# A change to a kernel

A Trainium2 kernel in Tile. Each change is traced through the code before it is run; then its result is given, and at the end why.

## The inputs

From the reference program:

~~~python
D_MODEL = 1024
BATCH = 1
SEQ = 256
DEPTH = 2
PLE_DIM = 256
N_ATTN_HEADS = 4
ATTN_HALF_DIM = 64
ATTN_V_DIM = 2 * ATTN_HALF_DIM
ATTN_WIDTH = N_ATTN_HEADS * 2 * ATTN_HALF_DIM
N_RWKV_HEADS = 8
RWKV_HEAD_DIM = 64
RWKV_WIDTH = N_RWKV_HEADS * RWKV_HEAD_DIM
DECAY_LORA = 64
AAA_LORA = 64
GATE_LORA = 128
RWKV_COLS = 3 * RWKV_WIDTH + DECAY_LORA + AAA_LORA + GATE_LORA
N_BRANCHES = 2
IN_COLS = 3 * ATTN_WIDTH + RWKV_COLS + N_BRANCHES * D_MODEL
D_FF = -(-8 * D_MODEL // (3 * 256)) * 256
NUM_BUCKETS = 32
MAX_DISTANCE = 128
Q_BLOCK = 128
NORM_EPS = 1e-6
SUBLN_EPS = 1e-5
GN_EPS = 64e-5
kernel_name = "hybrid_diffattn_rwkv7_gated_block"
_drawn_inputs = setup_inputs
def setup_inputs(seed: int = 0) -> dict:
    key = jax.random.key(seed)
    ks = iter(jax.random.split(key, 40))
    nrm = lambda shape, scale: jax.random.normal(next(ks), shape, jnp.float32) * scale
    gain = lambda shape: 1.0 + nrm(shape, 0.02)
    L, D = DEPTH, D_MODEL
    return {
        "x": nrm((BATCH, SEQ, D), 1.0),
        "p": nrm((DEPTH, BATCH, SEQ, PLE_DIM), 1.0),
        "rel_bias": nrm((NUM_BUCKETS, N_ATTN_HEADS, 2), 0.5),
        "norm_mix": gain((L, D)),
        "w_in": nrm((L, D, IN_COLS), D ** -0.5),
        "lam_q1": nrm((L, ATTN_HALF_DIM), 0.1),
        "lam_k1": nrm((L, ATTN_HALF_DIM), 0.1),
        "lam_q2": nrm((L, ATTN_HALF_DIM), 0.1),
        "lam_k2": nrm((L, ATTN_HALF_DIM), 0.1),
        "attn_subln": gain((L, ATTN_V_DIM)),
        "rwkv_mu": jax.random.uniform(next(ks), (L, RWKV_COLS), jnp.float32, 0.0, 1.0),
        "rwkv_w0": jax.random.uniform(next(ks), (L, RWKV_WIDTH), jnp.float32, -6.0, -1.0),
        "rwkv_w2": nrm((L, DECAY_LORA, RWKV_WIDTH), 0.1 * DECAY_LORA ** -0.5),
        "rwkv_a0": nrm((L, RWKV_WIDTH), 0.5),
        "rwkv_a2": nrm((L, AAA_LORA, RWKV_WIDTH), 0.5 * AAA_LORA ** -0.5),
        "rwkv_g2": nrm((L, GATE_LORA, RWKV_WIDTH), GATE_LORA ** -0.5),
        "rwkv_kk": 0.85 + nrm((L, RWKV_WIDTH), 0.05),
        "rwkv_ka": 1.0 + nrm((L, RWKV_WIDTH), 0.05),
        "rwkv_rk": nrm((L, N_RWKV_HEADS, RWKV_HEAD_DIM), 0.1),
        "rwkv_lnx_w": gain((L, RWKV_WIDTH)),
        "rwkv_lnx_b": nrm((L, RWKV_WIDTH), 0.02),
        "w_out_attn": nrm((L, ATTN_WIDTH, D), ATTN_WIDTH ** -0.5),
        "w_out_rwkv": nrm((L, RWKV_WIDTH, D), RWKV_WIDTH ** -0.5),
        "w_out": nrm((L, D, D), D ** -0.5),
        "norm_ffn": gain((L, D)),
        "w_ffn_gate": nrm((L, D, D_FF), D ** -0.5),
        "w_ffn_up": nrm((L, D, D_FF), D ** -0.5),
        "w_ffn_down": nrm((L, D_FF, D), D_FF ** -0.5),
        "norm_ple": gain((L, D)),
        "w_ple": nrm((L, PLE_DIM, D), PLE_DIM ** -0.5),
        "w_ple_gate": nrm((L, D, D), D ** -0.5),
        "norm_final": gain((D,)),
    }
def setup_inputs(seed=0):
    import zlib
    import numpy as np
    out = dict(_drawn_inputs(seed))
    spreads = {}
    factors = {'attn_subln': 5.231,
     'rwkv_w2': 8.0,
     'rwkv_kk': 3.964,
     'rwkv_ka': 2.772,
     'rwkv_lnx_w': 7.861,
     'rwkv_lnx_b': 6.96,
     'norm_ffn': 3.266,
     'norm_ple': 8.0,
     'norm_final': 2.887}
    for name, (base, spread) in spreads.items():
        noise = np.random.default_rng([zlib.crc32(name.encode()), seed]).standard_normal(out[name].shape)
        drawn = base * np.exp(spread * noise) if base else spread * noise
        out[name] = __import__('jax').numpy.asarray(drawn.astype(out[name].dtype))
    for name, factor in factors.items():
        out[name] = (out[name] * factor).astype(out[name].dtype)
    return out
~~~

## The kernel

This version passes the check below. Parts that the changes do not touch are left out, as marked.

~~~python
import math
from contextlib import ExitStack
import numpy as np
import concourse.bass as bass
import concourse.tile as tile
from concourse import mybir
from concourse._compat import with_exitstack
F32 = mybir.dt.float32
F32R = mybir.dt.float32r
I32 = mybir.dt.int32
AF = mybir.ActivationFunctionType
ALU = mybir.AluOpType
AX = mybir.AxisListType
P = 128
D = 1024
T = 256
L = 2
KT = D // P
DFF = 2816
NF = DFF // P
BPC = 8
NSLOT = 27
LEAD = 2
NSTEP = (4, 7)
NSTEP0 = (7,)
NFIRST = (8, 4)
NWARM = 11
FP0 = dict(pre=1.29, g0=1.05, g=0.75, vt=0.39, rk=1.13, di=1.56, su=0.7, tr=0.36, q0=2.0, q1=1.6, z=0.95, w=1.15,
          w2=0.71, u=2.27, s=1.8, gn0=8.42, gn1=10.4, s8=1.06)
FP1 = dict(pre=1.29, g0=1.05, g=0.75, vt=0.39, rk=1.13, di=1.56, su=0.7, tr=0.36, q0=2.0, q1=1.6, z=0.95, w=1.15,
          w2=0.71, u=2.27, s=1.8, gn0=8.42, gn1=10.4, s8=1.06)
FP = (FP0, FP1)
C_NM, C_NF, C_NP, C_MU, C_A0, C_KK, C_KA, C_LW, C_LB, C_RK, C_SL, C_LAM = (
    0, 8, 16, 24, 38, 42, 46, 50, 54, 58, 62, 63)
NPAR = 67
K_ID, K_TRI, K_MG, K_IND, K_BO, K_ONE, K_P0, K_P1, K_TOP = (
    0, 128, 256, 384, 386, 514, 642, 643, 644)
NCST = 645
def w_in_order():
    rw = [12 + i for i in (12, 13, 4, 5, 6, 7, 0, 1, 2, 3, 8, 9, 10, 11)]
    return rw, list(range(0, 8)), list(range(26, 42))
@with_exitstack
def trunk(ctx: ExitStack, tc: tile.TileContext, x_in, p_in, ws, par, lora, cst, fin, relb, onehot, out):
    nc = tc.nc
    V, A, G, PE = nc.vector, nc.scalar, nc.gpsimd, nc.tensor
    cp = ctx.enter_context(tc.tile_pool(name="cp", bufs=1))
    wp = ctx.enter_context(tc.tile_pool(name="wp", bufs=3))
    sp = ctx.enter_context(tc.tile_pool(name="sp", bufs=NSLOT))
    tp = ctx.enter_context(tc.tile_pool(name="tp", bufs=2))
    ps = ctx.enter_context(tc.tile_pool(name="ps", bufs=3, space=bass.MemoryType.PSUM))
    dp = ctx.enter_context(tc.tile_pool(name="dp", bufs=1, space=bass.MemoryType.DRAM))
    uid = [0]
    def nm(s):
        uid[0] += 1
        return f"{s}_{uid[0]}"
    def slot(shape, dt=F32, s="s"):
        return sp.tile(shape, dt, tag="s", name=nm(s))
    def slot8(shape, dt=F32, s="s8"):
        return sp.tile(shape, dt, tag="s8", bufs=1, name=nm(s))
    def small(shape, dt=F32, tag="sm", bufs=8):
        return tp.tile(shape, dt, tag=tag, bufs=bufs, name=nm(tag))
    def psmm():
        return ps.tile([P, 512], F32, tag="mm", bufs=3, name=nm("mm"))
    def psax():
        return ps.tile([P, 512], F32, tag="ax", bufs=5, name=nm("ax"))
    nblk = ws.shape[1] // P
    class Stream:
        def __init__(self):
            self.pos, self.made = 0, []
        def load(self, cuts=None):
            lo = len(self.made) * BPC
            n = min(BPC, nblk - lo)
            cuts = cuts or (0, n)
            raw = wp.tile([P, BPC * P], F32, tag="raw", bufs=4, name=nm("raw"))
            wh = wp.tile([P, BPC * P], F32R, tag="wh", bufs=3, name=nm("wh"))
            wl = wp.tile([P, BPC * P], F32R, tag="wl", bufs=3, name=nm("wl"))
            for a, b in zip(cuts, cuts[1:]):
                nc.sync.dma_start(out=raw[:, a * P:b * P], in_=ws[:, (lo + a) * P:(lo + b) * P])
            self.made.append((wh, wl))
            return [(raw[:, a * P:b * P], wh[:, a * P:b * P], wl[:, a * P:b * P]) for a, b in zip(cuts, cuts[1:])]
        def part(self, raw, wh, wl):
            A.copy(wh, raw)
            V.tensor_sub(wl, raw, wh.bitcast(F32))
        def make(self):
            for piece in self.load():
                self.part(*piece)
        def take(self, n):
            c, o = divmod(self.pos, BPC)
            assert o + n <= BPC
            while len(self.made) <= min(c + LEAD, (nblk - 1) // BPC):
                self.make()
            wh, wl = self.made[c]
            self.pos += n
            return wh[:, o * P:(o + n) * P], wl[:, o * P:(o + n) * P]
    def three(dst, lh, ll, rh, rl, first, last, **kw):
        PE.matmul(dst, lh, rh, start=first, stop=False, **kw)
        PE.matmul(dst, lh, rl, start=False, stop=False, **kw)
        PE.matmul(dst, ll, rh, start=False, stop=last, **kw)
    def wide_g(st, src, nk, bank=psmm):
        pm = bank()
        k = 0
        while k < nk:
            n = min(nk - k, BPC - st.pos % BPC, 4)
            wh, wl = st.take(n)
            for i in range(n):
                PE.matmul(pm, wh[:, i * P:(i + 1) * P], src[k + i][2], start=k + i == 0, stop=False, skip_group_check=True)
            for i in range(n):
                PE.matmul(pm[:, 0:T], wl[:, i * P:(i + 1) * P], src[k + i][0], start=False, stop=k + i == nk - 1,
                          skip_group_check=True)
            k += n
            yield 0.33 * n
        return pm[:, 0:T], pm[:, T:2 * T]
    def product_g(dst, st, hs, nk):
        k = 0
        while k < nk:
            n = min(nk - k, BPC - st.pos % BPC, 4)
            wh, wl = st.take(n)
            for i in range(n):
                three(dst, wh[:, i * P:(i + 1) * P], wl[:, i * P:(i + 1) * P],
                      hs[k][0], hs[k][1], k == 0, k == nk - 1)
                k += 1
            yield 0.33 * n
    def by_token(dst, x, tb, wh, wl, first, last):
        tk = slice(tb * P, (tb + 1) * P)
        PE.matmul(dst, x[0][:, tk], wh, start=first, stop=False, skip_group_check=True)
        PE.matmul(dst, x[1][:, tk], wh, start=False, stop=False, skip_group_check=True)
        PE.matmul(dst, x[0][:, tk], wl, start=False, stop=last, skip_group_check=True)
    def product(dst, st, hs, nk):
        for _ in product_g(dst, st, hs, nk):
            pass
    def bank_g(st, src, nk):
        pm = psmm()
        for i in range(2):
            yield from product_g(pm[:, i * T:(i + 1) * T], st, src, nk)
        return pm.rearrange("p (a t) -> p a t", a=2)
    def banks(st, src, acc, nk, n=4, prep=None, steps=NSTEP):
        state = {"norm": inv_rms(acc)}
        def step():
            try:
                next(state["norm"])
            except StopIteration as e_:
                state["rs"], state["bc"] = e_.value
                state["norm"] = None
        def gen():
            return bank_g(st, src, nk)
# ... lines 146 to 159 left out
        def stats():
            while state["norm"] is not None:
                step()
            return state["rs"], state["bc"]
        return pair, gen, stats
    def run(g):
        while True:
            try:
                next(g)
            except StopIteration as e_:
                return e_.value
    xs = cp.tile([P, KT, T], F32, name="xs")
    pr = cp.tile([P, L, NPAR], F32, name="pr")
# ... lines 173 to 176 left out
    for _ in range(NWARM):
# ... lines 178 to 186 left out
    cs = cp.tile([P, NCST], F32, name="cs")
    nc.sync.dma_start(out=cs, in_=cst)
    ident = cs[:, K_ID:K_ID + P]
# ... lines 190 to 195 left out
        V.tensor_scalar(out=y, in0=x.bitcast(I32), scalar1=-0.5, scalar2=1595932665.0, op0=ALU.mult, op1=ALU.add)
# ... lines 197 to 199 left out
        V.scalar_tensor_tensor(out=u, in0=t, scalar=-0.703952253, in1=x, op0=ALU.mult, op1=ALU.mult)
        V.scalar_tensor_tensor(out=y1, in0=u, scalar=1.681914091, in1=y, op0=ALU.add, op1=ALU.mult)
# ... lines 202 to 205 left out
        V.scalar_tensor_tensor(out=u, in0=t, scalar=r, in1=x, op0=ALU.mult, op1=ALU.mult)
        V.scalar_tensor_tensor(out=q, in0=u, scalar=-1.25 / r, in1=u, op0=ALU.add, op1=ALU.mult)
        V.scalar_tensor_tensor(out=y2, in0=q, scalar=1.875, in1=y1, op0=ALU.add, op1=ALU.mult)
        return y2
    def pairs(s):
        return slot([P, 2, 2, T], F32R, s)
    def parts_of(t, i):
        return t[:, i, 0], t[:, i, 1], t[:, i].rearrange("p a t -> p (a t)")
    def scaled_parts(g8, first=KT):
        hs, acc, x2 = [], [None], []
        def more(n):
            for k in range(len(hs), min(n, KT)):
                one(k)
        def one(k):
            if k % 2 == 0:
                x2[:] = [pairs("x")]
            xh, xl, both = hs_ = parts_of(x2[0], k % 2)
            g = g8[:, k:k + 1]
            A.activation(xh, xs[:, k], AF.Copy, scale=g)
            V.scalar_tensor_tensor(out=xl, in0=xs[:, k], scalar=g, in1=xh.bitcast(F32), op0=ALU.mult, op1=ALU.subtract)
            hs.append(hs_)
            acc[0] = add_square(acc[0], k)
        more(first)
        return hs, acc, more
    def add_square(acc, k):
        sq = tp.tile([P, T], F32, tag="t1", bufs=3, name=nm("sq"))
        A.square(sq, xs[:, k])
        if acc is None:
            return sq
        a2 = tp.tile([P, T], F32, tag="acc", bufs=2, name=nm("acc"))
        V.tensor_add(a2, acc, sq)
        return a2
    def rms(acc):
        pt = psax()
        for tb in range(2):
            tc.keep_in_program_order(
                PE.matmul(pt[:, tb:tb + 1], acc[0][:, tb * P:(tb + 1) * P], ones[:, 0:1], start=True, stop=True))
        ms = small([P, 2])
        V.tensor_scalar(out=ms, in0=pt[:, 0:2], scalar1=1.0 / D, scalar2=1e-6, op0=ALU.mult, op1=ALU.add)
        return rsqrt(ms, 2, "rs")
    def inv_rms(acc):
        rs = rms(acc)
        R = tp.tile([P, 2, P], F32, tag="t1", bufs=3, name=nm("R"))
        G.tensor_copy(R, rs.unsqueeze(2).broadcast_to([P, 2, P]))
        yield 0.0
        pb = psax()
        for tb in range(2):
            PE.transpose(pb[:, tb * P:(tb + 1) * P], R[:, tb], ident)
        bc = tp.tile([P, T], F32, tag="bc", bufs=2, name=nm("bc"))
        V.tensor_copy(bc, pb[:, 0:T])
        return rs, bc
    def over2(bc):
        return bc.unsqueeze(1).broadcast_to([P, 2, T])
    def split(src, scale, hi, lo):
        A.activation(hi, src, AF.Copy, scale=scale)
        V.scalar_tensor_tensor(out=lo, in0=src, scalar=scale, in1=hi.bitcast(F32),
                               op0=ALU.mult, op1=ALU.subtract)
    bias = cp.tile([P, 8, T], F32, name="bias")
    def bias_load():
        rb = slot([33, 8], F32, "rb")
        oh = slot([33, 384], F32, "oh")
# ... lines 267 to 272 left out
        vd = dp.tile([8, 384], F32, name="vd")
        nc.sync.dma_start(out=vd, in_=vec)
        yield
        vr = dp.tile([P, 8, 384], F32, name="vr")
# ... lines 277 to 282 left out
    def layer(l):
        pl = pr[:, l]
        fp = FP[l]
        rw, at, gt = w_in_order()
# ... lines 287 to 289 left out
        hs, acc, more = scaled_parts(pl[:, C_NM:C_NM + KT], 1 if l == 0 else KT)
# ... lines 291 to 294 left out
        lo_sb = cp.tile([P, 3, 512], F32, name=nm("lora"), tag="lora")
        w2x, a2, g2 = lo_sb[0:65, 0], lo_sb[64:128, 1], lo_sb[:, 2]
        omu = small([P, 14], tag="omu", bufs=1)
        V.tensor_scalar(out=omu, in0=pl[:, C_MU:C_MU + 14], scalar1=-1.0, scalar2=1.0, op0=ALU.mult, op1=ALU.add)
# ... lines 299 to 301 left out
        V.tensor_scalar(out=oka, in0=pl[:, C_KA:C_KA + 4], scalar1=-0.5, scalar2=1.0, op0=ALU.mult, op1=ALU.add)
        zpair, zbank, stats = banks(st, hs, acc, KT, NFIRST[l], *((more, NSTEP0) if l == 0 else ()))
        early = {}
        half = [slice(0, 64), slice(64, 128)]
        zl = slot([P, 2, T], F32, "zl")
        zk = slot([P, 4, T], F32, "zk")
        zr = slot([P, 4, T], F32, "zr")
        zv = slot([P, 4, T], F32, "zv")
        qk = [slot([P, 4, T], F32, "q"), slot([P, 4, T], F32, "k")]
        vt = slot([P, 2, 512], F32, "vt")
# ... lines 312 to 315 left out
        def shift_bank(b):
# ... lines 317 to 330 left out
            zp = tp.tile([P, 2, T + 1], F32, tag="g2", bufs=3, name=nm("zp"))
            G.memset(zp[:, :, 0:1], 0.0)
            V.tensor_mul(zp[:, :, 1:T + 1], pm, over2(bc))
            for i in range(2):
                m = rw[2 * b + i] - 12
                zb = tp.tile([P, T], F32, tag="t1", bufs=3, name=nm("zb"))
# ... lines 337 to 342 left out
        def gate_bank(b):
            if b % 2 == 0:
                ta.append(slot([P, 4, T], F32, "ta"))
            pm = yield from zbank()
            d_ = ta[b // 2][:, 2 * (b % 2):2 * (b % 2) + 2]
            V.tensor_mul(d_, pm, over2(stats()[1]))
            A.activation(d_, d_, AF.Tanh, scale=0.5)
        oa = slot([P, 2, 4, P], F32, "oa")
        osum = small([P, 2, 4], tag="os", bufs=1)
        def attention_lambda():
            lp = small([P, 2], tag="lp", bufs=1)
            V.tensor_mul(lp, pl[:, C_LAM:C_LAM + 4:2], pl[:, C_LAM + 1:C_LAM + 4:2])
            plm = psax()
            PE.matmul(plm[:, 0:2], ones, lp, start=True, stop=True)
            le = small([P, 2], tag="le", bufs=1)
            A.activation(le, plm[:, 0:2], AF.Exp)
            lam = small([P, 1], tag="lam", bufs=1)
            V.scalar_tensor_tensor(out=lam, in0=le[:, 0:1], scalar=lam_init, in1=le[:, 1:2],
                                   op0=ALU.add, op1=ALU.subtract)
            return lam
        def scores(hd):
            e_ = tp.tile([P, 2, 384], F32, tag="e", bufs=1, name=nm("e"))
# ... lines 365 to 384 left out
            W_ = tp.tile([P, 384], F32, tag="aW", bufs=1, name=nm("W"))
# ... lines 386 to 390 left out
        def weighted(hd, W_):
# ... lines 392 to 394 left out
            WT = tp.tile([P, 384], F32, tag="WT", bufs=1, name=nm("WT"))
# ... lines 396 to 403 left out
            for tb in range(2):
                junk = tp.tile([P, P], F32, tag="acc", bufs=2, name=nm("junk"))
                A.activation(junk, pav[:, tb * P:(tb + 1) * P], AF.Square, accum_out=osum[:, tb, hd:hd + 1])
        def attention_norm():
            V.tensor_scalar(out=osum, in0=osum, scalar1=1.0 / P, scalar2=1e-5, op0=ALU.mult, op1=ALU.add)
            orr = rsqrt(osum.rearrange("p a b -> p (a b)"), 8)
            oa8 = oa.rearrange("p b h v -> p (b h) v")
            V.tensor_mul(oa8, oa8, orr.unsqueeze(2).broadcast_to([P, 8, P]))
        def attention_out():
            sl = small([P, 1], tag="sl", bufs=1)
            V.tensor_scalar_mul(sl, pl[:, C_SL:C_SL + 1], 1.0 - lam_init)
            for tb in range(2):
                pt = psax()
                for hd in range(4):
                    PE.transpose(pt[:, hd * P:(hd + 1) * P], oa[:, tb, hd], ident)
                tk = slice(tb * P, (tb + 1) * P)
                split(pt.rearrange("p (h t) -> p h t", h=4), sl, oh_[:, :, tk], ol_[:, :, tk])
                yield 0.5
        def branch_bank(g_, b, src):
            pm = yield from bank_g(st, src, 4)
            d_ = ta[g_ + b // 2][:, 2 * (b % 2):2 * (b % 2) + 2]
            V.scalar_tensor_tensor(out=d_, in0=d_, scalar=1.0, in1=pm, op0=ALU.add, op1=ALU.mult)
# ... lines 426 to 463 left out
        def advance():
            try:
                return next(main)
            except StopIteration:
                state["end"] = True
                return 1e9
        def need(b):
            while b not in done:
                advance()
        credit = [0.0]
        def fill(t):
            credit[0] += t
            while credit[0] > 0 and not state["end"]:
                w_ = advance()
                if w_ > 0:
                    credit[0] -= w_
# ... lines 480 to 483 left out
        sg = tp.tile([P, T], F32, tag="sg", bufs=1, name=nm("sg"))
        A.activation(sg, zl[:, 1], AF.Tanh, scale=0.5)
        V.tensor_scalar(out=sg, in0=sg, scalar1=0.5, scalar2=0.5, op0=ALU.mult, op1=ALU.add)
# ... lines 487 to 493 left out
        V.tensor_scalar(out=ld, in0=ld, scalar1=ce, scalar2=ce, op0=ALU.mult, op1=ALU.add)
        need(NFIRST[l] // 2)
        Pd = slot([P, 4, T], F32, "Pd")
        Pi = slot([P, 4, T], F32, "Pi")
        for jp in range(2):
            pc = psax()
            for jj in range(2):
                for tb in range(2):
                    j = 2 * jp + jj
                    PE.matmul(pc[:, jj * T + tb * P:jj * T + (tb + 1) * P],
                              ld[:, tb, j * P:(j + 1) * P], tri, start=True, stop=True)
            A.activation(Pd[:, 2 * jp:2 * jp + 2], pc.rearrange("p (j t) -> p j t", j=2), AF.Exp)
            A.activation(Pi[:, 2 * jp:2 * jp + 2], pc.rearrange("p (j t) -> p j t", j=2), AF.Exp, scale=-1.0)
        th = slot([P, 4, T], F32, "th")
        for jp in range(2):
            pa = psax()
            for jj in range(2):
                j = 2 * jp + jj
                PE.matmul(pa[:, jj * T:(jj + 1) * T], a2[:, j * P:(j + 1) * P], zl[64:128, 0], start=True, stop=True)
                A.activation(th[:, j], pa[:, jj * T:(jj + 1) * T], AF.Tanh, scale=0.5, bias=ha0[:, j:j + 1])
# ... lines 514 to 527 left out
        V.tensor_scalar(out=km, in0=pss[:, 0:16], scalar1=1e-24, scalar2=None, op0=ALU.max)
        ky = rsqrt(km, 16)
        KR = slot([P, 16, 64], F32, "KR")
        A.copy(KR, ky.unsqueeze(2).broadcast_to([P, 16, 64]))
        need(NFIRST[l] // 2 + 2)
        kn = slot([P, 4, T], F32, "kn")
        for jp in range(2):
            pb = psax()
            for jj in range(2):
                for tb in range(2):
                    o = ((2 * jp + jj) * 2 + tb) * 2
                    PE.transpose(pb[:, (jj * 2 + tb) * P:(jj * 2 + tb + 1) * P], KR[:, o:o + 2].rearrange("p a b -> p (a b)"),
                                 ident)
            V.tensor_mul(kn[:, 2 * jp:2 * jp + 2], kk[:, 2 * jp:2 * jp + 2], pb.rearrange("p (j t) -> p j t", j=2))
            fill(fp['pre'] * 0.6)
        kp = slot([P, 4, T], F32, "kp")
        V.tensor_mul(kp, zk, kq)
        fill(fp['pre'])
        def pt16(ap):
            return ap.rearrange("p j (c t) -> p (j c) t", c=4)
        RA = [[slot([P, 8, P], F32, "RA") for _ in range(2)] for _ in range(2)]
        NK = slot8([P, 16, 2, 64], F32, "NK")
        nb = slot([P, 4, T], F32, "nb")
        V.scalar_tensor_tensor(out=nb, in0=th, scalar=1.0, in1=kn, op0=ALU.add, op1=ALU.mult)
        fill(fp['pre'])
        V.scalar_tensor_tensor(out=NK[:, :, 0], in0=pt16(nb), scalar=-0.5, in1=pt16(Pi), op0=ALU.mult, op1=ALU.mult)
        fill(fp['pre'])
        V.tensor_mul(NK[:, :, 1], pt16(kp), pt16(Pi))
        fill(fp['pre'])
        for jp in range(2):
            js = slice(2 * jp, 2 * jp + 2)
            for e in range(2):
                h = half[e]
                ra = RA[e][jp]
                A.copy(ra[h, :, 0:1], pt16(kn[:, js])[h, :, 0:1])
                V.tensor_mul(ra[h, :, 1:64], pt16(kn[:, js])[h, :, 1:64], pt16(Pd[:, js])[h, :, 0:63])
                V.tensor_mul(ra[h, :, 64:128], pt16(zr[:, js])[h], pt16(Pd[:, js])[h])
                fill(fp['pre'])
        PC = small([P, 16], tag="PC", bufs=1)
        A.copy(PC.unsqueeze(2), pt16(Pd)[:, :, 63:64])
        need(6)
        rk = slot([P, 4, T], F32, "rk")
        for j in range(4):
            V.scalar_tensor_tensor(out=rk[:, j], in0=zr[:, j], scalar=pl[:, C_RK + j:C_RK + j + 1], in1=kp[:, j],
                                   op0=ALU.mult, op1=ALU.mult)
        fill(fp['g0'])
        AT = slot([P, 16, 32], F32, "AT")
        RK = [slot([P, 16, 64], F32, "RK") for _ in range(2)]
        L2 = slot([P, 16, 64], F32, "L2")
        quar = [slice(32 * i, 32 * i + 32) for i in range(4)]
        for i in range(4):
            G.memset(L2[quar[i], :, quar[1 - i % 2]], 0.0)
        mg = cs[:, K_MG:K_MG + P]
        def mask4(h, lo):
            n = h.stop - h.start
            return mg[h, lo:lo + 64].unsqueeze(1).broadcast_to([n, 4, 64])
        for j in range(4):
            pgs = [psax(), psax()]
            for c in range(4):
                for e in range(2):
                    PE.matmul(pgs[e][:, c * P:(c + 1) * P], NK[half[e], 4 * j + c].rearrange("p a s -> p (a s)"),
                              RA[e][j // 2][half[e], 4 * (j % 2) + c], start=True, stop=True)
            for e in range(2):
                h, oh = half[e], half[1 - e]
                ra = RA[e][j // 2]
                pg = pgs[e]
                pg3 = pg.rearrange("p (i s) -> p i s", i=4)
                for b in range(2):
                    A.copy(AT[quar[2 * e + b], 4 * j:4 * j + 4], pg3[quar[b], :, quar[b]])
                A.copy(L2[quar[e], 4 * j:4 * j + 4, quar[e]], pg3[0:32, :, 32:64])
                V.tensor_mul(ra[oh, 4 * (j % 2):4 * (j % 2) + 4, 0:64], pg3[64:128, :, 0:64], mask4(half[1], 0))
                V.tensor_mul(RK[e][:, 4 * j:4 * j + 4], pg3[:, :, 64:128], mask4(slice(0, P), 64))
                fill(fp['g'])
        SV = [slot([P, 16, 64], F32, "SV") for _ in range(2)]
        UV = [slot([P, 16, 64], F32, "UV") for _ in range(2)]
        NT = [slot([P, 8, P], F32, "NT") for _ in range(2)]
        for tb in range(2):
            pv = psax()
            for j in range(4):
                PE.transpose(pv[:, j * P:(j + 1) * P], zv[:, j, tb * P:(tb + 1) * P], ident)
            pv4 = pv.rearrange("p (j e v) -> p j e v", j=4, e=2)
            for r in range(2):
                c = 2 * tb + r
                for e in range(2):
                    A.copy(SV[e][half[1 - e], c::4], pv4[half[r], :, e])
                    A.copy(UV[e][64:128, c::4], pv4[half[r], :, e])
            fill(fp['vt'])
        for i4 in range(4):
            pn = psax()
            for i in range(4):
                PE.transpose(pn[:, i * P:(i + 1) * P], NK[:, 4 * i4 + i].rearrange("p a s -> p (a s)"), ident)
            A.copy(NT[i4 // 2][:, 4 * (i4 % 2):4 * (i4 % 2) + 4], pn.rearrange("p (i v) -> p i v", i=4))
            fill(fp['vt'])
        bo = slot([P, 4, T], F32, "bo")
        def bonus(jp):
            pb = psax()
            for jj in range(2):
                PE.matmul(pb[:, jj * T:(jj + 1) * T], bones, rk[:, 2 * jp + jj], start=True, stop=True)
            V.tensor_mul(bo[:, 2 * jp:2 * jp + 2], zv[:, 2 * jp:2 * jp + 2], pb.rearrange("p (j t) -> p j t", j=2))
            fill(fp['rk'])
        def lanes(t):
            return t.rearrange("q p (b j) -> q j p b", b=2)
        p0, p1, p0h = (cs[:, k:k + 1] for k in (K_P0, K_P1, K_TOP))
        dti = tp.tile([P, 16, 32], F32, tag="g2", bufs=3, name=nm("dti"))
        V.transpose(dti, lanes(AT))
        BT = slot([P, 16, 32], F32, "BT")
        G.memset(BT[:, :, 0:16], 0.0)
        A.activation(BT[:, :, 16:32], AT[:, :, 16:32], AF.Copy, scale=p0h)
        fill(fp['di'])
        X = tp.tile([P, 16, 16], F32, tag="X", bufs=1, name=nm("X"))
        V.tensor_scalar_mul(X, dti[:, :, 0:16], p0)
        V.scalar_tensor_tensor(out=X, in0=dti[:, :, 16:32], scalar=p1, in1=X, op0=ALU.mult, op1=ALU.add)
        DD = tp.tile([P, 16, 16], F32, tag="DD", bufs=1, name=nm("DD"))
        G.memset(DD, 0.0)
        G.memset(DD.rearrange("p a b -> p (a b)")[:, 0:256:17], 1.0)
        def diagonal(t):
            return bass.AP(t.tensor, t.offset, [t.ap[0], [8 * 17, 2], [16, 8], [1, 8]])
        D8, X8 = diagonal(DD), diagonal(X)
        V.tensor_copy(D8[:, :, 1, 0:1], X8[:, :, 1, 0:1])
        for t in range(2, 8):
            pd = tp.tile([P, 2, 7, 7], F32, tag="t1", bufs=3, name=nm("pd"))
            V.tensor_mul(pd[:, :, 0:t, 0:t], D8[:, :, 0:t, 0:t].rearrange("p b s c -> p b c s"),
                         X8[:, :, t:t + 1, 0:t].broadcast_to([P, 2, t, t]))
            V.tensor_reduce(out=D8[:, :, t, 0:t], in_=pd[:, :, 0:t, 0:t], axis=AX.X, op=ALU.add)
            fill(fp['su'])
            if t == 5:
                bonus(0)
        u8 = tp.tile([P, 8, 8], F32, tag="u8", bufs=1, name=nm("u8"))
        for dst_, lhs, rhs in ((u8, X[:, 8:16, 0:8], DD[:, 0:8, 0:8]), (DD[:, 8:16, 0:8], DD[:, 8:16, 8:16], u8)):
            p3 = tp.tile([P, 8, 8, 8], F32, tag="g2", bufs=3, name=nm("p3"))
            V.tensor_mul(p3, lhs.unsqueeze(2).broadcast_to([P, 8, 8, 8]),
                         rhs.rearrange("p m s -> p s m").unsqueeze(1).broadcast_to([P, 8, 8, 8]))
            V.tensor_reduce(out=dst_, in_=p3, axis=AX.X, op=ALU.add)
            fill(fp['s8'])
        bonus(1)
        D2 = slot([P, 2, 16, 32], F32, "D2")
        Dt, Ds = D2[:, 0], D2[:, 1]
        for tile_, src in ((Ds, DD.rearrange("p t s -> p s t")), (Dt, DD)):
            ex = tp.tile([P, 16, 32], F32, tag="g2", bufs=3, name=nm("ex"))
            V.tensor_scalar_mul(ex[:, :, 0:16], src, p0)
            V.tensor_scalar_mul(ex[:, :, 16:32], src, p1)
            V.transpose(lanes(tile_), ex)
            fill(fp['tr'])
        Q1 = slot([P, 16, 32], F32, "Q1")
        T3 = slot([P, 16, 32], F32, "T3")
        def blocks(lhs, rhs):
            dst = psax()
            for i in range(16):
                for q in quar:
                    PE.matmul(dst[q, i * 32:(i + 1) * 32], lhs[q, i], rhs[q, i], start=True, stop=True,
                              tile_position=(q.start, q.start))
            return dst.rearrange("p (i s) -> p i s", i=16)
        fill(fp['q0'])
        A.copy(Q1, blocks(BT, Ds))
        fill(fp['q1'])
        V.tensor_add(T3, blocks(Q1, Dt), Dt)
        for e in range(2):
            A.copy(L2[quar[2 + e], :, quar[e]], T3[quar[1 + 2 * e]])
        fill(fp['q1'])
        for e in range(2):
            G.memset(SV[e][half[e], 0::4], 0.0)
        yb = slot([P, 4, T], F32, "yb")
        def four(pt):
            return pt[:, 0:256].rearrange("p (j v) -> p j v", j=4)
        for c in range(4):
            ch = c // 2
            pz = psax()
            for j in range(4):
                for e in range(2):
                    PE.matmul(four(pz)[half[e], j], RA[e][j // 2][:, 4 * (j % 2) + c, 0:64], SV[e][:, 4 * j + c],
                              start=True, stop=True)
            Z = tp.tile([P, 4, 64], F32, tag="Z", bufs=2, name=nm("Z"))
            A.copy(Z, four(pz))
            fill(fp['z'])
            pw = psax()
            for j in range(4):
                for e in range(2):
                    for a in range(2):
                        q, r = quar[2 * e + a], quar[2 * a + e]
                        PE.matmul(four(pw)[r, j], T3[q, 4 * j + c], Z[q, j], start=j == 0, stop=False,
                                  tile_position=(q.start, r.start), skip_group_check=True)
            W1 = tp.tile([P, 4, 64], F32, tag="Z", bufs=2, name=nm("W1"))
            A.copy(W1[0:64], four(pw)[0:64])
            fill(fp['w'])
            pw2 = psax()
            for j in range(4):
                PE.matmul(four(pw2)[64:128, j], L2[0:64, 4 * j + c], W1[0:64, j], start=True, stop=True)
            V.tensor_copy(W1[64:128], four(pw2)[64:128])
            for e in range(2):
                G.tensor_copy(UV[e][0:32, c::4], W1[quar[e]])
            fill(fp['w2'])
            for j in range(4):
                PE.matmul(four(pw)[64:128, j], L2[64:128, 4 * j + c], W1[64:128, j], start=False, stop=j == 3,
                          skip_group_check=True)
            V.tensor_copy(UV[0][32:64, c::4], four(pw)[quar[2]])
            A.copy(UV[1][32:64, c::4], four(pw)[quar[3]])
            fill(fp['u'])
            if c < 3:
                pS = psax()
                for j in range(4):
                    for e in range(2):
                        PE.matmul(four(pS)[half[e], j], NT[j // 2][:, 4 * (j % 2) + c, half[e]], UV[e][:, 4 * j + c],
                                  start=True, stop=True)
                S1 = four(pS)
                if c > 0:
                    S1 = tp.tile([P, 4, 64], F32, tag="Z2", bufs=1, name=nm("S1"))
                for e in range(2):
                    h = half[e]
                    if c > 0:
                        V.tensor_add(S1[h], four(pS)[h], SV[e][h, c::4])
                    V.tensor_mul(SV[e][h, c + 1::4], S1[h], PC[h, c::4].unsqueeze(2).broadcast_to([64, 4, 64]))
                fill(fp['s'])
            if c % 2 == 0:
                continue
            py = [psax(), psax()]
            for j in range(4):
                for e in range(2):
                    for cc in (c - 1, c):
                        if cc > 0:
                            PE.matmul(four(py[e])[half[cc % 2], j], RA[e][j // 2][half[e], 4 * (j % 2) + cc, 64:128],
                                      SV[e][half[e], 4 * j + cc], start=j == 0, stop=False, skip_group_check=True)
            for j in range(4):
                for e in range(2):
                    for cc in (c - 1, c):
                        PE.matmul(four(py[e])[half[cc % 2], j], RK[e][:, 4 * j + cc], UV[e][:, 4 * j + cc],
                                  start=cc == 0 and j == 0, stop=j == 3, skip_group_check=True)
            yc = tp.tile([P, 4, 2, 64], F32, tag="g2", bufs=3, name=nm("yc"))
            ys = tp.tile([P, 4, 2, 64], F32, tag="g2", bufs=3, name=nm("ys"))
            mu = small([P, 4, 2], tag="mu", bufs=1)
            for e in range(2):
                V.tensor_reduce(out=mu[:, :, e], in_=four(py[e]), axis=AX.X, op=ALU.add, negate=True)
                V.scalar_tensor_tensor(out=yc[:, :, e], in0=mu[:, :, e:e + 1].broadcast_to([P, 4, 64]), scalar=1.0 / 64,
                                       in1=four(py[e]), op0=ALU.mult, op1=ALU.add)
            A.square(ys, yc)
            va = small([P, 8], tag="va", bufs=1)
# ... lines 763 to 765 left out
            V.tensor_mul(yc.rearrange("p j e v -> p (j e) v"), yc.rearrange("p j e v -> p (j e) v"),
                         yr.unsqueeze(2).broadcast_to([P, 8, 64]))
            fill(fp['gn0'] if ch == 0 else fp['gn1'])
            pt = psax()
            for j in range(4):
                PE.transpose(pt[:, j * P:(j + 1) * P], yc[:, j].rearrange("p e v -> p (e v)"), ident)
            for j in range(4):
                A.activation(yb[:, j, ch * P:(ch + 1) * P], pt[:, j * P:(j + 1) * P], AF.Identity,
# ... lines 774 to 776 left out
        yl = slot([P, 4, T], F32R, "yl")
        for jp in range(2):
            js = slice(2 * jp, 2 * jp + 2)
            pgate = psax()
            for jj in range(2):
                j = 2 * jp + jj
                PE.matmul(pgate[:, jj * T:(jj + 1) * T], g2[:, j * P:(j + 1) * P], sg, start=True, stop=True)
            V.tensor_add(yb[:, js], yb[:, js], bo[:, js])
            V.tensor_mul(yg[:, js], yb[:, js], pgate.rearrange("p (j t) -> p j t", j=2))
            split(yg[:, js], 1.0, yh[:, js], yl[:, js])
        fill(1e6)
        yrs = [(yh[:, k], yl[:, k]) for k in range(4)]
        ms = []
        for b in range(4):
# ... lines 791 to 797 left out
            ms += [parts_of(m2, k) for k in range(2)]
        def residual(src, nk):
            for n in range(KT):
                for pm in run(wide_g(st, src, nk)):
                    V.tensor_add(xs[:, n], xs[:, n], pm)
        residual(ms, KT)
        hs, acc, _ = scaled_parts(pl[:, C_NF:C_NF + KT])
# ... lines 805 to 807 left out
        for f in range(NF):
# ... lines 809 to 812 left out
            gu = tp.tile([P, 2, T], F32, tag="g2", bufs=3, name=nm("gu"))
# ... lines 814 to 816 left out
            else:
                for i, bank in enumerate((psmm, psax)):
                    ga, gb = run(wide_g(st, hs, KT, bank))
                    gs = tp.tile([P, T], F32, tag="t1", bufs=3, name=nm("gs"))
# ... lines 821 to 823 left out
            t_ = tp.tile([P, T], F32, tag="t1", bufs=3, name=nm("ft"))
# ... lines 825 to 836 left out
        hs, acc, _ = scaled_parts(pl[:, C_NP:C_NP + KT])
# ... lines 838 to 842 left out
        def embed(b):
            pm = run(bank_g(st, pes, 2))
            eh = ehs[b // 2][:, 2 * (b % 2):2 * (b % 2) + 2]
            A.activation(eh, pm, AF.Copy, scale=0.5)
        def gated(b, pm, n, i=0):
            bc = stats()[1]
            gu = tp.tile([P, 2, T], F32, tag="g2", bufs=3, name=nm("gu"))
            gu = gu[:, 0:n] if n == 2 else gu[:, 0]
            r_ = slice(2 * (b % 2), 2 * (b % 2) + 2) if n == 2 else 2 * (b % 2) + i
            x_ = xs[:, 2 * b:2 * b + 2] if n == 2 else xs[:, 2 * b + i]
            V.tensor_mul(gu, pm, over2(bc) if n == 2 else bc)
            A.activation(gu, gu, AF.Tanh, scale=0.5)
            V.scalar_tensor_tensor(out=gu, in0=gu, scalar=1.0, in1=ehs[b // 2][:, r_], op0=ALU.add, op1=ALU.mult)
            V.tensor_add(x_, x_, gu)
# ... lines 857 to 871 left out
    def last_embedding(pes, hs, acc):
# ... lines 873 to 878 left out
        def embed(h):
            pe = [psax(), psax()]
            for k in range(2):
                wh, wl = st.take(4)
                for tb in range(2):
                    by_token(pe[tb], pes[k], tb, wh, wl, k == 0, k == 1)
            for tb in range(2):
                A.activation(eh[h][:, tb], pe[tb], AF.Copy, scale=0.5)
        def turned(h):
            for tb in range(2):
                pt = psax()
                for i in range(4):
                    PE.transpose(pt[:, i * P:(i + 1) * P], xs[:, 4 * h + i, tb * P:(tb + 1) * P], ident)
                V.tensor_add(xe[h][:, tb], pt, eh[h][:, tb])
        def piece(pm, tb, h, i, lo=0, n=512):
            c = slice(lo, lo + n)
            t = tp.tile([P, 512], F32, tag="g2", bufs=3, name=nm("t"))[:, 0:n]
            x_ = xe[h][:, tb, c]
            A.activation(t, pm[:, 0:n], AF.Tanh, scale=rh[:, tb:tb + 1])
            V.tensor_mul(t, t, eh[h][:, tb, c])
            V.tensor_add(x_, x_, t)
            A.activation(t, x_, AF.Square, accum_out=ss[:, tb, i:i + 1])
            V.tensor_mul(y[tb][:, h, c], x_, gb[:, h, c])
        def end(tb, n):
            pre = small([P, 1])
            V.tensor_scalar(out=pre, in0=ss[:, tb, 0:1], scalar1=1.0 / D, scalar2=1e-6, op0=ALU.mult, op1=ALU.add)
            for i in range(1, n):
                ms = small([P, 1])
                V.scalar_tensor_tensor(out=ms, in0=ss[:, tb, i:i + 1], scalar=1.0 / D, in1=pre, op0=ALU.mult, op1=ALU.add)
                pre = ms
            rs = rsqrt(ms, 1)
            A.activation(y[tb][:, 0], y[tb][:, 0], AF.Copy, scale=rs)
            V.tensor_scalar_mul(y[tb][:, 1], y[tb][:, 1], rs)
            for h, q in ((0, nc.scalar if tb else nc.sync), (1, nc.sync)):
                q.dma_start(out=out[tb * P:(tb + 1) * P, h * 512:(h + 1) * 512], in_=y[tb][:, h])
# ... lines 914 to 948 left out
def _blocks(w, cols=P):
    K, N = w.shape
    return w.reshape(K // P, P, N // cols, cols).transpose(1, 2, 0, 3)
def _stream(inp, l):
    wi = _blocks(inp["w_in"][l])
    rw, at, gt = w_in_order()
# ... lines 955 to 969 left out
def _rows(v):
    return v.reshape(-1, P).T
def _params(inp, l):
    half = lambda v: np.concatenate([v, np.zeros_like(v)])[:, None]
    return np.concatenate([
        _rows(inp["norm_mix"][l]), _rows(inp["norm_ffn"][l]), _rows(inp["norm_ple"][l]), _rows(inp["rwkv_mu"][l]),
        _rows(inp["rwkv_a0"][l]), _rows(inp["rwkv_kk"][l]), _rows(inp["rwkv_ka"][l]), _rows(inp["rwkv_lnx_w"][l]),
        _rows(inp["rwkv_lnx_b"][l]), _rows(inp["rwkv_rk"][l].reshape(-1)), _rows(inp["attn_subln"][l]),
        half(inp["lam_q1"][l]), half(inp["lam_k1"][l]), half(inp["lam_q2"][l]), half(inp["lam_k2"][l])], 1)
def _lora(inp, l):
    o = np.zeros((P, 3, 512), np.float32)
    o[0:64, 0] = inp["rwkv_w2"][l]
    o[64, 0] = inp["rwkv_w0"][l]
    o[64:128, 1] = inp["rwkv_a2"][l]
    o[:, 2] = inp["rwkv_g2"][l]
    return o
# ... lines 986 to 989 left out
    same = (i[:, None] // 64) == (i[None] // 64)
# ... lines 991 to 1002 left out
def _onehot():
    d = 255 - np.arange(384)
    n = np.maximum(d, 0)
    nf = np.maximum(n, 16).astype(np.float32)
    large = 16 + (np.log(nf / np.float32(16)) / np.float32(math.log(128 / 16)) * np.float32(16)).astype(np.int32)
    b = np.where(n < 16, n, np.minimum(large, 31))
    b = np.where(d < 0, 32, b)
    o = np.zeros((33, 384), np.float32)
    o[b, np.arange(384)] = 1.0
    return o
def kernel(**inputs):
# ... lines 1014 to 1029 left out
    for k in arrays:
        arrays[k] = np.ascontiguousarray(arrays[k], dtype=np.float32)
        args.append(nc.dram_tensor(k, arrays[k].shape, F32, kind="ExternalInput").ap())
    args.append(nc.dram_tensor("out", (T, D), F32, kind="ExternalOutput").ap())
# ... lines 1034 to 1038 left out
~~~

## The check

Each version is built for the chip and then run in the instruction-level simulator with its race detector on. The run must end, and the outputs must be finite and agree with the reference within bounds. A version can fail by a data race, a semaphore race, a deadlock, NaN or inf, wrong values, a read of memory that it has not written, or a refusal by the build. The simulator fills memory that was never written with NaN and refuses most reads of bytes that still belong to an earlier tile. Tile gives a tile its slot at its first write; tiles of one tag take their slots in the order in which the code first writes them, while other ready work may be reordered; a deadlock over slots is found when the kernel is built. The race detector takes semaphore waits and drains, with what follows from them, as order. Queue order serves between TensorE's matmuls and transposes, except in the row-tile case below; on another engine it does not order a compute instruction's write after an earlier compute instruction's read, whatever the distance. It also counts as data races, when nothing orders them, two engines on one PSUM bank and 32-partition quadrant, reads included; two matmuls from different row tiles of one tiling mode into one bank and quadrant; and two Pool instructions in which different Q7 cores both read or both write the same 16 partitions, the cores being counted from each operand's start partition. A wait on an engine's compute instruction covers its earlier compute instructions. Most reads of SBUF or PSUM bytes last written under another tensor's name are refused, padding included.

## Change 1, to the kernel above

~~~diff
--- before.py
+++ after.py
@@ -545,7 +545,7 @@
         fill(fp['pre'])
         def pt16(ap):
             return ap.rearrange("p j (c t) -> p (j c) t", c=4)
-        RA = [[slot([P, 8, P], F32, "RA") for _ in range(2)] for _ in range(2)]
+        RA = [slot([P, 8, P], F32, "RA") for _ in range(2)]
         NK = slot8([P, 16, 2, 64], F32, "NK")
         nb = slot([P, 4, T], F32, "nb")
         V.scalar_tensor_tensor(out=nb, in0=th, scalar=1.0, in1=kn, op0=ALU.add, op1=ALU.mult)
@@ -556,13 +556,12 @@
         fill(fp['pre'])
         for jp in range(2):
             js = slice(2 * jp, 2 * jp + 2)
-            for e in range(2):
-                h = half[e]
-                ra = RA[e][jp]
-                A.copy(ra[h, :, 0:1], pt16(kn[:, js])[h, :, 0:1])
-                V.tensor_mul(ra[h, :, 1:64], pt16(kn[:, js])[h, :, 1:64], pt16(Pd[:, js])[h, :, 0:63])
-                V.tensor_mul(ra[h, :, 64:128], pt16(zr[:, js])[h], pt16(Pd[:, js])[h])
-                fill(fp['pre'])
+            ra = RA[jp]
+            A.copy(ra[:, :, 0:1], pt16(kn[:, js])[:, :, 0:1])
+            V.tensor_mul(ra[:, :, 1:64], pt16(kn[:, js])[:, :, 1:64], pt16(Pd[:, js])[:, :, 0:63])
+            fill(fp['pre'])
+            V.tensor_mul(ra[:, :, 64:128], pt16(zr[:, js]), pt16(Pd[:, js]))
+            fill(fp['pre'])
         PC = small([P, 16], tag="PC", bufs=1)
         A.copy(PC.unsqueeze(2), pt16(Pd)[:, :, 63:64])
         need(6)
@@ -572,33 +571,26 @@
                                    op0=ALU.mult, op1=ALU.mult)
         fill(fp['g0'])
         AT = slot([P, 16, 32], F32, "AT")
-        RK = [slot([P, 16, 64], F32, "RK") for _ in range(2)]
+        MK = [[slot([P, 8, P], F32, "MK") for _ in range(2)] for _ in range(2)]
         L2 = slot([P, 16, 64], F32, "L2")
         quar = [slice(32 * i, 32 * i + 32) for i in range(4)]
         for i in range(4):
             G.memset(L2[quar[i], :, quar[1 - i % 2]], 0.0)
         mg = cs[:, K_MG:K_MG + P]
-        def mask4(h, lo):
-            n = h.stop - h.start
-            return mg[h, lo:lo + 64].unsqueeze(1).broadcast_to([n, 4, 64])
         for j in range(4):
             pgs = [psax(), psax()]
             for c in range(4):
                 for e in range(2):
                     PE.matmul(pgs[e][:, c * P:(c + 1) * P], NK[half[e], 4 * j + c].rearrange("p a s -> p (a s)"),
-                              RA[e][j // 2][half[e], 4 * (j % 2) + c], start=True, stop=True)
+                              RA[j // 2][half[e], 4 * (j % 2) + c], start=True, stop=True)
             for e in range(2):
-                h, oh = half[e], half[1 - e]
-                ra = RA[e][j // 2]
-                pg = pgs[e]
-                pg3 = pg.rearrange("p (i s) -> p i s", i=4)
+                pg3 = pgs[e].rearrange("p (i s) -> p i s", i=4)
                 for b in range(2):
                     A.copy(AT[quar[2 * e + b], 4 * j:4 * j + 4], pg3[quar[b], :, quar[b]])
                 A.copy(L2[quar[e], 4 * j:4 * j + 4, quar[e]], pg3[0:32, :, 32:64])
-                V.tensor_mul(ra[oh, 4 * (j % 2):4 * (j % 2) + 4, 0:64], pg3[64:128, :, 0:64], mask4(half[1], 0))
-                V.tensor_mul(RK[e][:, 4 * j:4 * j + 4], pg3[:, :, 64:128], mask4(slice(0, P), 64))
+                V.tensor_mul(MK[e][j // 2][:, 4 * (j % 2):4 * (j % 2) + 4], pg3, mg.unsqueeze(1).broadcast_to([P, 4, P]))
                 fill(fp['g'])
-        SV = [slot([P, 16, 64], F32, "SV") for _ in range(2)]
+        S = slot([P, 16, 64], F32, "S")
         UV = [slot([P, 16, 64], F32, "UV") for _ in range(2)]
         NT = [slot([P, 8, P], F32, "NT") for _ in range(2)]
         for tb in range(2):
@@ -609,7 +601,6 @@
             for r in range(2):
                 c = 2 * tb + r
                 for e in range(2):
-                    A.copy(SV[e][half[1 - e], c::4], pv4[half[r], :, e])
                     A.copy(UV[e][64:128, c::4], pv4[half[r], :, e])
             fill(fp['vt'])
         for i4 in range(4):
@@ -684,18 +675,21 @@
         for e in range(2):
             A.copy(L2[quar[2 + e], :, quar[e]], T3[quar[1 + 2 * e]])
         fill(fp['q1'])
-        for e in range(2):
-            G.memset(SV[e][half[e], 0::4], 0.0)
         yb = slot([P, 4, T], F32, "yb")
         def four(pt):
             return pt[:, 0:256].rearrange("p (j v) -> p j v", j=4)
         for c in range(4):
             ch = c // 2
             pz = psax()
+            if c > 0:
+                for j in range(4):
+                    for e in range(2):
+                        PE.matmul(four(pz)[half[e], j], RA[j // 2][half[e], 4 * (j % 2) + c, 0:64], S[half[e], 4 * j + c],
+                                  start=j == 0, stop=False, skip_group_check=True)
             for j in range(4):
                 for e in range(2):
-                    PE.matmul(four(pz)[half[e], j], RA[e][j // 2][:, 4 * (j % 2) + c, 0:64], SV[e][:, 4 * j + c],
-                              start=True, stop=True)
+                    PE.matmul(four(pz)[half[e], j], MK[e][j // 2][64:128, 4 * (j % 2) + c, 0:64], UV[e][64:128, 4 * j + c],
+                              start=c == 0 and j == 0, stop=j == 3, skip_group_check=True)
             Z = tp.tile([P, 4, 64], F32, tag="Z", bufs=2, name=nm("Z"))
             A.copy(Z, four(pz))
             fill(fp['z'])
@@ -731,11 +725,8 @@
                 S1 = four(pS)
                 if c > 0:
                     S1 = tp.tile([P, 4, 64], F32, tag="Z2", bufs=1, name=nm("S1"))
-                for e in range(2):
-                    h = half[e]
-                    if c > 0:
-                        V.tensor_add(S1[h], four(pS)[h], SV[e][h, c::4])
-                    V.tensor_mul(SV[e][h, c + 1::4], S1[h], PC[h, c::4].unsqueeze(2).broadcast_to([64, 4, 64]))
+                    V.tensor_add(S1, four(pS), S[:, c::4])
+                V.tensor_mul(S[:, c + 1::4], S1, PC[:, c::4].unsqueeze(2).broadcast_to([P, 4, 64]))
                 fill(fp['s'])
             if c % 2 == 0:
                 continue
@@ -744,12 +735,12 @@
                 for e in range(2):
                     for cc in (c - 1, c):
                         if cc > 0:
-                            PE.matmul(four(py[e])[half[cc % 2], j], RA[e][j // 2][half[e], 4 * (j % 2) + cc, 64:128],
-                                      SV[e][half[e], 4 * j + cc], start=j == 0, stop=False, skip_group_check=True)
+                            PE.matmul(four(py[e])[half[cc % 2], j], RA[j // 2][half[e], 4 * (j % 2) + cc, 64:128],
+                                      S[half[e], 4 * j + cc], start=j == 0, stop=False, skip_group_check=True)
             for j in range(4):
                 for e in range(2):
                     for cc in (c - 1, c):
-                        PE.matmul(four(py[e])[half[cc % 2], j], RK[e][:, 4 * j + cc], UV[e][:, 4 * j + cc],
+                        PE.matmul(four(py[e])[half[cc % 2], j], MK[e][j // 2][:, 4 * (j % 2) + cc, 64:128], UV[e][:, 4 * j + cc],
                                   start=cc == 0 and j == 0, stop=j == 3, skip_group_check=True)
             yc = tp.tile([P, 4, 2, 64], F32, tag="g2", bufs=3, name=nm("yc"))
             ys = tp.tile([P, 4, 2, 64], F32, tag="g2", bufs=3, name=nm("ys"))
~~~

### Trace

1. The diff, hunk by hunk.
- Hunk 1: `RA` goes from four `s` slots to two, [128, 8, 128] fp32, indexed by `jp` only.
- Hunk 2: `RA[jp]` is filled on all 128 partitions by one ScalarE copy and two VectorE multiplies.
- Hunk 3: `RK` (two slots) becomes `MK` (four slots, [128, 8, 128]); `mask4` goes; the `pgs` matmuls read `RA[j // 2][half[e]]`; one multiply writes all of `pg3 * mg` into `MK`; `SV` (two slots) becomes `S` (one).
- Hunk 4: the ScalarE copies into `SV` go.
- Hunk 5: the GpSimd memsets of `SV` go; the single 128-row matmul into `pz` (tag `ax`) becomes two loops of 64-row matmuls.
- Hunk 6: the state update runs on 128 partitions, into `S`.
- Hunk 7: the `py` matmuls read `RA`, `S` and `MK[..., 64:128]`.

2. Slots. Old: RA 4, RK 2, SV 2, eight in all. New: RA 2, MK 4, S 1, seven. While the `j` loop runs the old code holds RA 4 + RK 2 = 6 and the new one RA 2 + MK up to 4 = 6. Each `MK` tile is 8 × 128 × 4 = 4096 bytes a partition, the size of `slot([P, 4, T])`, so the slot size stays. `MK[e][1]` takes its slot at j = 2, later than `RK` did. No slot deadlock follows from these counts.

3. `RA`. `pt16(kn[:, js])` is [128, 8, 64]. Columns 0:1, 1:64 and 64:128 are written on every partition, so each later read of `RA` finds its bytes. `kn` and `Pd` both start at partition 0, so both SBUF inputs share a quadrant. Partitions `half[e]` hold what `RA[e][jp][half[e]]` held.

4. `MK`. `pg3` is [128, 4, 128], filled by four matmuls, c = 0..3, with 128 output partitions each. The multiply takes one PSUM input and one SBUF input, which VectorE allows. j = 0 writes `MK[e][0][:, 0:4]`, j = 1 `[:, 4:8]`, j = 2 and 3 the same in `MK[e][1]`: full cover. The block `[64:128, :, 0:64]` uses `mg[64:128, 0:64]`, equal to `mask4(half[1], 0)`; the block `[:, :, 64:128]` uses `mg[:, 64:128]`, equal to the old `RK` mask. The block `[0:64, :, 0:64]` is new and never read; `cs` is loaded whole by `dma_start(out=cs, in_=cst)`. `_consts` is left out, and nothing here rests on it. The ScalarE copies and the VectorE multiply on one bank are different engines on one tile, which Tile serializes.

5. `S` without the memset. Is `S[:, 0::4]` read? The first `pz` loop sits under `if c > 0`, the add under `if c > 0`, the `py` read under `if cc > 0`. At c = 0 `S[:, 1::4]` is written from `pS`, at c = 1 `S[:, 2::4]`, at c = 2 `S[:, 3::4]`; each is read one trip later. `pS` is written on both halves, columns 0:256, by 128-row matmuls. No unwritten read. The removed copies and memsets take only their own waits on `pv` and the `SV` slots with them; `UV[e][64:128, c::4]` still receives the same `pv4[half[r], :, e]` that the old `SV[e][half[1 - e]]` held.

6. `pz` at c = 0. Only the second loop runs. Both operands start at partition 64 with 64 rows for e = 0 and e = 1, so every matmul has row tile 64; the outputs go to partitions 0:64 or 64:128, column tiles 0 and 64. One row tile, different column tiles: queue order serves. `start` is set at j = 0 for both e, clearing the bits on quadrants 0-1 and 2-3; j = 1..3 land on columns 64:256 with clear bits and overwrite. The product is right, with state zero.

7. `pz` at c = 1, first loop. `lhsT` is `RA[j // 2][half[e], ..., 0:64]`, 64 rows by 64 columns, and the moving operand is `S[half[e], ...]`. The Trainium skill, "TensorE: Matmul & The Clock Gate", states that the row tile follows the operands' start partition and the column tile the output's. So e = 0 is tile (0, 0) writing quadrants 0-1, and e = 1 is tile (64, 64) writing quadrants 2-3. The row tiles differ but the quadrants are disjoint, so this loop alone has no conflict. The flags match step 6: start at j = 0 on each half, overwrite after.

8. `pz` at c = 1, second loop. For e = 0 the operands are `MK[0][..][64:128, ., 0:64]` and `UV[0][64:128, .]`: 64 rows from partition 64, output `four(pz)[half[0], j]`. That is tile (64, 0), writing quadrants 0-1 of the bank. The first loop's e = 0 matmuls, tile (0, 0), wrote the same quadrants and the same columns. Both are 64 × 64 tiles, one tiling mode, different row tiles. Does anything order them beyond the queue? The order is: first loop j = 3, e = 0 (row 0, quadrants 0-1); j = 3, e = 1 (row 64, quadrants 2-3); second loop j = 0, e = 0 (row 64, quadrants 0-1). No line lies between the loops. Tile gives two TensorE instructions on one PSUM tile queue order only. The second loop's semaphore waits are on `MK` (VectorE, long finished) and `UV` (ScalarE's `pv4` copies, at most the earlier trips' writers); all these precede the first loop's matmuls and say nothing of their completion. The Trainium skill, "PSUM — Partial Sum Buffer", states that different row tiles may not access one bank together, that software must order them, and that such writes into one bank and quadrant raise the collision. The check counts this pair as a data race. For e = 1 both loops use tile (64, 64) and are ordered by the queue. The e = 0 pair recurs at c = 2 and c = 3, in both layers. The old code avoided it by one 128-row matmul over the stacked `RA[e]` and `SV[e]`.

9. Are the flags refused first? Every new matmul carries `skip_group_check=True`, and operand pairs share a start partition of 0 or 64, with outputs at 0 or 64. The printed lines show no illegal operand.

10. `py`. Bank `py[e]` receives first-loop matmuls from row tile `half[e]` only, one row tile a bank. The second loop uses `MK[..][:, ., 64:128]` with 128 rows, a different tiling mode (128 × 64), so the rule on row tiles within one mode does not reach it. Index `4 * (j % 2) + cc` in `MK[e][j // 2]` matches the write in step 4, and the values equal the old `RK[e][:, 4 * j + cc]`.

11. Weighing. Space, slots, coverage and arithmetic close in steps 2 to 7, 9 and 10. The one fault is step 8: row tiles 0 and 64 writing quadrants 0-1 of the `pz` bank with no semaphore between them. It does not depend on the schedule, since no wait on the first loop exists for the second. The forecast is a data race reported at c = 1 of layer 0.

Verdict before the run: it fails with a data race (chance of passing: 7 in 100).

### Result

The version failed with a data race.

~~~text
PsumBankConflict: PSUM bank conflict (core 0): PE WRITE(ax_314_1776) and the earlier PE WRITE(ax_314_1776) both use PSUM bank 3, partitions 0-31, and nothing orders them: the earlier instruction is PE instruction #1003 and engine PE is only synchronized with PE instructions through #975. PSUM collision: two Tensor Engine matmuls from different row tiles (stationary operands at SBUF partitions 0 and 64, tiling mode 64x64) write the same PSUM bank quadrant (partitions 0-63 and 0-63) without ordering. The PE array runs different row tiles of one tiling mode concurrently; on trn2 this is NRT error 1004 (PSUM_COLLISION) at 4 or more fp32 columns per matmul and silently wrong sums at 1-2 columns.
Prior Instruction I-1783 :  PE Matmult out=[dt.float32@ax_314_1776_set+192:[[512, 64], [1, 64]]] in=[dt.float32@S_209_1160_set+832:[[1024, 64], [1, 64]], dt.float32@RA_169_873_set+640:[[1024, 64], [1, 64]]] start_tensor_calc=False stop_tensor_calc=False tile_size=(64, 64) tile_position=(0, 0) 
Current Instruction I-1785 :  PE Matmult out=[dt.float32@ax_314_1776_set:[[512, 64], [1, 64]]] in=[dt.float32@UV_210_1161_set+65600:[[1024, 64], [1, 64]], dt.float32@MK_189_1005_set+65664:[[1024, 64], [1, 64]]] start_tensor_calc=False stop_tensor_calc=False tile_size=(64, 64) tile_position=(64, 0) 
~~~

## Trying a fix

Step 8 found this: I-1783, reading `RA` and `S` at tile (0, 0), and I-1785, reading `MK` and `UV` at tile (64, 0), write PSUM bank 3, partitions 0-63, of `ax_314_1776`, while PE is synchronized only through #975, before #1003. The second product must leave that row tile.

~~~diff
--- before.py
+++ after.py
@@ -593,4 +593,6 @@
         S = slot([P, 16, 64], F32, "S")
         UV = [slot([P, 16, 64], F32, "UV") for _ in range(2)]
+        for e in range(2):
+            V.memset(UV[e][0:64], 0.0)
         NT = [slot([P, 8, P], F32, "NT") for _ in range(2)]
         for tb in range(2):
@@ -689,5 +691,5 @@
             for j in range(4):
                 for e in range(2):
-                    PE.matmul(four(pz)[half[e], j], MK[e][j // 2][64:128, 4 * (j % 2) + c, 0:64], UV[e][64:128, 4 * j + c],
+                    PE.matmul(four(pz)[half[e], j], MK[e][j // 2][:, 4 * (j % 2) + c, 0:64], UV[e][:, 4 * j + c],
                               start=c == 0 and j == 0, stop=j == 3, skip_group_check=True)
             Z = tp.tile([P, 4, 64], F32, tag="Z", bufs=2, name=nm("Z"))
~~~

With 128 rows the second product runs in the 128 by 64 mode, as `py` already does after 64-row matmuls on its bank. `UV[e][0:64]` is zero until trip c writes its own columns after `pz`, so the upper rows of `MK` add nothing if finite; their mask block rests on the left-out constants. No slot or bank is added, and VectorE does the memset, so no Pool core pairing arises. Remaining risks are a non-finite unused block or a hidden fault. Chance of passing: 88 in 100.

The patched version passed the check.

The pass confirms the cure: the outputs now agree with the reference and no pair is reported, though the patched version was not run on a chip. It gives up the 64-row second product: half of its 128 rows are zeros from `UV`, at the price of two memsets a layer. The block of `MK` that was never read now is, and its finiteness rested on the left-out mask constants. No other printed place needs the mend.

## Why change 1 failed

The rule is that of the Trainium skill, "PSUM — Partial Sum Buffer", with which the message agrees: software must order different row tiles of one tiling mode that write one bank and quadrant. The original kernel formed `pz` with one 128-row matmul for each `j` and `e`, so the `pz` bank met no 64-row tile.

A chip would be harmed: these matmuls write 64 fp32 columns, and that page gives error 1004 from 4 columns up (not run).

The trace in hindsight. The forecast of the trace was right, and step 8 decided it, down to the trip and the two tiles.

The first run settled the builder's side of steps 2 and 9, but stopped before any output. The pass of the patched version adds the values: steps 4 and 10 rest on lines that it keeps, and its outputs agree with the reference. The matmul of step 6 is widened to 128 rows in it, with the flags kept. The `py` matmuls of step 10 are unchanged in it and pass the check's rule on tiling modes, which settles nothing for the chip. The patched `pz` bank rests on that rule too, since 64-row matmuls and 128-row matmuls now write the same quadrants of it. Step 4's remark that the block `[0:64, :, 0:64]` is never read holds for the change, not for the patched version. No second fault showed.

To carry over. When a 128-row matmul is split into 64-row matmuls that accumulate into one PSUM tile, list for each output quadrant the start partition of every matmul's operands. Two different start partitions on one bank and quadrant within one tiling mode are not ordered by the TensorE queue.
